# A change to a kernel

A Trainium2 kernel in raw Bass. Each change is traced through the code before it is run; then its result is given, and at the end why.

## The inputs

From the reference program:

~~~python
D_MODEL = 1024
BATCH = 1
SEQ = 256
DEPTH = 2
NORM_EPS = 1e-6
ROPE_THETA = 500000.0
A_HEADS = 4
A_HEAD_DIM = 64
A_WIDTH = A_HEADS * A_HEAD_DIM
A_DECAY_LORA = 64
A_ICLR_LORA = 64
A_GATE_LORA = 160
A_GN_EPS = 64e-5
A_SIZES = (A_WIDTH, A_WIDTH, A_WIDTH, A_DECAY_LORA, A_ICLR_LORA, A_GATE_LORA)
A_PROJ = sum(A_SIZES)
B_HEADS = 4
B_HEAD_DIM = 64
B_WIDTH = B_HEADS * B_HEAD_DIM
B_ROT_DIM = B_HEAD_DIM // 4
B_PATTERNS = ((128, 1), (512, 4), (2048, 16))
B_BLOCK = 128
B_PROJ = 3 * B_WIDTH
C_HEADS = 4
C_NOPE_DIM = 128
C_ROPE_DIM = 64
C_V_DIM = 128
C_Q_LORA = 256
C_KV_LORA = 128
C_WIDTH = C_HEADS * C_V_DIM
C_Q_BLOCK = 128
C_PROJ = C_Q_LORA + C_KV_LORA + C_ROPE_DIM
MIX_WIDTH = A_WIDTH + B_WIDTH + C_WIDTH
P_TOTAL = A_PROJ + B_PROJ + C_PROJ
D_FF = ((8 * D_MODEL + 767) // 768) * 256
HEAD_DIM = 64
MEM_HEADS = 4
MEM_WIDTH = MEM_HEADS * HEAD_DIM
SB_HEADS = (D_MODEL - MEM_WIDTH) // (2 * HEAD_DIM)
MOBA_HEADS = SB_HEADS
SB_WIDTH = SB_HEADS * HEAD_DIM
def setup_inputs(seed=0):
    out = dict(first_inputs(seed))
    for name, value in second_inputs(seed + 1).items():
        if name != "x":
            out[name + "_2"] = value
    return out
def setup_inputs(seed=0):
    import zlib
    import numpy as np
    out = dict(_drawn_inputs(seed))
    spreads = {}
    factors = {'attn_norm_g': 2.669,
     'a_decay_up': 5.286,
     'a_k_k': 7.391,
     'a_k_a': 5.259,
     'a_ln_w': 6.452,
     'a_ln_b': 5.55,
     'c_q_norm_g': 8.0,
     'c_kv_norm_g': 8.0,
     'final_norm_g': 2.668,
     'norm_g_2': 5.115,
     'mem_norm_g_2': 8.0,
     'final_norm_g_2': 2.797}
    for name, (base, spread) in spreads.items():
        noise = np.random.default_rng([zlib.crc32(name.encode()), seed]).standard_normal(out[name].shape)
        drawn = base * np.exp(spread * noise) if base else spread * noise
        out[name] = __import__('jax').numpy.asarray(drawn.astype(out[name].dtype))
    for name, factor in factors.items():
        out[name] = (out[name] * factor).astype(out[name].dtype)
    return out
~~~

## The kernel

This version passes the check below. Parts that the changes do not touch are left out, as marked.

~~~python
import math
from contextlib import ExitStack
import numpy as np
import concourse.bass as bass
from concourse import mybir
fp32 = mybir.dt.float32
f32r = mybir.dt.float32r
i32 = mybir.dt.int32
ALU = mybir.AluOpType
ACT = mybir.ActivationFunctionType
AX = mybir.AxisListType
T, D, DEPTH, P = 256, 1024, 2, 128
NT = T // P
KT = D // P
# ... lines 15 to 17 left out
HD = 64
AW = 256
# ... lines 20 to 27 left out
T_WA, T_XG, T_K, T_R, T_V, T_MISC, T_CKV, T_CQ, T_BQ, T_BK = 0, 1, 2, 4, 6, 8, 9, 10, 12, 14
N_PT = 16
# ... lines 30 to 35 left out
Q_G, Q_MU, Q_W0, Q_A0, Q_KK, Q_KA, Q_RK, Q_LW, Q_LB, Q_CQ, Q_CKV, Q_GF = 0, 8, 17, 19, 21, 23, 25, 27, 29, 31, 33, 34
N_PRM = 42
# ... lines 38 to 40 left out
    at = 0
# ... lines 42 to 53 left out
        array, at, w = CONSTS[name]
# ... lines 55 to 107 left out
    ch = p % HD
# ... lines 109 to 116 left out
class Chain:
    def __init__(self, eng, sem, own):
        self.eng, self.sem, self.own, self.count = eng, sem, own, {}
    def post(self, ins, name=None):
        name = name or self.own
        self.count[name] = self.count.get(name, 0) + 1
        ins.then_inc(self.sem(name), 1)
    def sync(self, name=None):
        name = name or self.own
        self.eng.wait_ge(self.sem(name), self.count[name])
    def __call__(self, ins, name=None):
        self.post(ins, name)
        self.sync(name)
# ... lines 130 to 157 left out
def two(ap):
    return ap.rearrange("p (j t) -> p j t", j=2)
def row_of(dram, layer, *index):
    return dram[(bass.ds(layer, 1), *index)].rearrange("a p n -> p (a n)")
class Kernel:
# ... lines 163 to 167 left out
        self.HI = self.sb("act_hi", [P, KT, T], f32r)
        self.LO = self.sb("act_lo", [P, KT, T], f32r)
        self.SS = self.sb("norm_ss", [P, 2 * NT])
        self.RS = self.sb("norm_rs", [P, 2 * NT])
        self.cst_sb = {"both": self.sb("consts_both", [P, WIDTH["both"]])}
        self.banks = [ctx.enter_context(nc.psum_tensor(f"bank{i}", [P, 512], fp32)) for i in range(8)]
    def sb(self, name, shape, dt=fp32, c=None):
        return (c or self.ctx).enter_context(self.nc.sbuf_tensor(name, shape, dt))
    def sem(self, name):
        if name not in self.sems:
            self.sems[name] = self.ctx.enter_context(self.nc.semaphore(name))
        return self.sems[name]
    def cst(self, name):
        array, at, w = CONSTS[name]
        return self.cst_sb[array][:, at:at + w]
# ... lines 183 to 195 left out
    def norm_scale(self, dve, ch, tag, src, xn, n=0):
        V, RS = self.nc.vector, self.RS[:, n:n + NT]
# ... lines 198 to 225 left out
    def mm_channel(self, st, i, bank, HI, LO):
        TE = self.nc.tensor
# ... lines 228 to 235 left out
    def mm_token(self, st, i, outs, ks, HI, LO, first, final):
        TE = self.nc.tensor
# ... lines 238 to 250 left out
class Attention:
# ... lines 252 to 266 left out
    def softmax_max(self, dve, ch, g, kt, scale, bias):
        V, nh = self.K.nc.vector, self.groups[g]
        for t in range(NT):
            n, i = kt[t], nh // 2
            dve.wait_ge(self.K.sem("scores"), NT * g + t + 1)
            for b in range(2):
                src = self.K.banks[(6 if t == 0 else 4) + b][:, 0:i * n].rearrange("p (i n) -> p i n", i=i)
                dst = self.PR[:, t, b:nh:2, 0:n]
                if bias is None:
                    ch.post(V.tensor_scalar(dst, src, scale, None, ALU.mult))
                else:
                    row = bias[t].rearrange("p (i n) -> p i n", i=1).to_broadcast([P, i, n])
                    ch.post(V.scalar_tensor_tensor(dst, src, scale, row, ALU.mult, ALU.add))
            ch.sync()
            V.tensor_reduce(self.NM[:, t, 0:nh], self.PR[:, t, 0:nh, 0:n], AX.X, ALU.max,
                            negate=True).then_inc(self.K.sem("maxes"), 1)
    def softmax_exp(self, act, g, kt):
        for t in range(NT):
            act.wait_ge(self.K.sem("maxes"), NT * g + t + 1)
            for x in range(self.groups[g]):
                pr = self.PR[:, t, x, 0:kt[t]]
                last = self.K.nc.scalar.activation(pr, pr, ACT.Exp, bias=self.NM[:, t, x:x + 1],
                                                   accum_out=self.SU[:, t, x:x + 1])
            last.then_inc(self.K.sem("exps"), 1)
    def softmax_div(self, dve, ch, g, kt):
        V, nh = self.K.nc.vector, self.groups[g]
        for t in range(NT):
            dve.wait_ge(self.K.sem("exps"), NT * g + t + 1)
            ch(V.reciprocal(self.SU[:, t, 0:nh], self.SU[:, t, 0:nh]))
            for x in range(nh):
                pr = self.PR[:, t, x, 0:kt[t]]
                last = V.tensor_scalar(pr, pr, self.SU[:, t, x:x + 1], None, ALU.mult)
            last.then_inc(self.K.sem("probs"), 1)
    def transpose(self, pe, g, kt):
        full = kt[0] == T
        for x in range(self.groups[g]):
            if x == 0:
                pe.wait_ge(self.K.sem("probs"), NT * (g + 1))
            for s in range(NT):
                for t in range(NT):
                    if s * P < kt[t]:
                        at = s * T + (t * P if s == 0 or full else 0)
                        last = self.K.nc.tensor.transpose(
                            self.K.banks[4 + x][:, at:at + P], self.PR[:, t, x, s * P:(s + 1) * P],
                            self.K.cst("ident"))
            last.then_inc(self.K.sem("probs_T"), 1)
    def copy_T(self, act, g, kt):
        w = kt[0] + kt[1]
        for x in range(self.groups[g]):
            act.wait_ge(self.K.sem("probs_T"), self.before(g) + x + 1)
            self.K.nc.scalar.activation(self.PRT[:, x, 0:w], self.K.banks[4 + x][:, 0:w],
                                        ACT.Copy).then_inc(self.K.sem("probs_T_sb"), 1)
    def values(self, pe, g, kt, value, out):
# ... lines 320 to 326 left out
        last.then_inc(self.K.sem("values"), 1)
def block_setup(K):
    nc, io, sem, RT = K.nc, K.io, K.sem, K.RT
    V = nc.vector
    with ExitStack() as c:
# ... lines 332 to 334 left out
        with nc.Block() as block:
            @block.sync
            def _(sp):
                sp.dma_start(K.cst_sb["both"][:, :], io["consts_both"]).then_inc(sem("consts_in"), 16)
# ... lines 339 to 343 left out
            def _(dve):
                ch = Chain(dve, sem, "dve_step")
# ... lines 346 to 366 left out
            def _(act):
                act.wait_ge(sem("angles"), 2)
                act.wait_ge(sem("consts_in"), 16)
                nc.scalar.activation(RT[:, :, :], RT[:, :, :], ACT.Sin, bias=K.cst("zero")).then_inc(sem("tables"), 1)
                act.wait_ge(sem("tables"), 1)
        K.clear()
def block_mix1(K, layer):
    nc, io, sem, cst, banks = K.nc, K.io, K.sem, K.cst, K.banks
    V, S, TE, G = nc.vector, nc.scalar, nc.tensor, nc.gpsimd
    HI, LO, RT = K.HI, K.LO, K.RT
    with ExitStack() as c:
# ... lines 378 to 380 left out
        PRM = K.sb("prm", [P, N_PRM], c=c)
        SML = K.sb("small_w", [P, N_SMALL], c=c)
        UP = SML[:, 0:768].rearrange("p (a c) -> p a c", a=3)
        WUQ = SML[:, 768:2304].rearrange("p (k c) -> p k c", k=2)
        WUKV = SML[:, 2304:3328]
        PJ = K.sb("proj", [P, N_PT, T], c=c)
        DV = K.sb("dil_v", [P, NT, 256], c=c)
        at = Attention(K, c, "1", [4, 4])
        DS = K.sb("shift_diff", [P, 2, T], c=c)
        OMKA = K.sb("one_minus_ka", [P, 2], c=c)
        RW = K.sb("rwkv_bufs", [P, 13, 512], c=c)
        flat = lambda i: RW[:, i, :]
        TH, SX = two(flat(0)), two(flat(1))
        SG, AA, GG = two(flat(2)), two(flat(3)), two(flat(4))
        LDT = flat(0)
        ECE = RW[:, 5:7, :].rearrange("p i (t e c) -> p i t e c", t=2, e=2)
        EN = two(flat(1))
        KK, K2, T1, T2 = two(flat(7)), two(flat(8)), two(flat(2)), two(flat(0))
# ... lines 399 to 401 left out
        YA, YB = two(flat(7)), two(flat(8))
# ... lines 403 to 411 left out
        FR = K.sb("decay_logs", [P, 2, 2, 4], c=c)
        FX = K.sb("decay_between", [P, 3, 2], c=c)
        QK = K.sb("roped", [P, 4, T], c=c)
# ... lines 415 to 421 stand in the diff
        R1, R2 = K.sb("rope_a", [P, 2, T], c=c), K.sb("rope_b", [P, 2, T], c=c)
        XN = GM[:, :, :, :].rearrange("p u e c -> p (u e c)")[:, 0:NT * D].rearrange("p (t d) -> p t d", t=NT)
        prm = lambda q, i=0: PRM[:, q + i:q + i + 1]
        unit = lambda t, h: 4 * t + h
        def rope(src, rot, f, dst, ch, name):
            ch.post(V.tensor_tensor(R1[:, :, :], src, RT[:, 2 * f:2 * f + 1, :].to_broadcast([P, 2, T]), ALU.mult))
            ch(V.tensor_tensor(R2[:, :, :], two(rot), RT[:, 2 * f + 1:2 * f + 2, :].to_broadcast([P, 2, T]), ALU.mult))
            ch(V.tensor_tensor(dst, R1[:, :, :], R2[:, :, :], ALU.add), name)
        def token_mix(dve, ch, q):
# ... lines 431 to 433 left out
            ch.post(V.tensor_tensor(DS[:, 0:n, 1:T], PJ[:, a:a + n, 0:T - 1], PJ[:, a:a + n, 1:T], ALU.subtract))
            ch(V.tensor_scalar(DS[:, 0:n, 0:1], PJ[:, a:a + n, 0:1], -1.0, None, ALU.mult))
            for x, t in enumerate(tiles):
# ... lines 437 to 483 stand in the diff
                for h in range(4):
# ... lines 485 to 487 left out
                    rhs = AR[b, i, t, :, :]
# ... lines 489 to 500 stand in the diff
                    if lv == 0:
# ... lines 502 to 504 left out
                    for x in range(4):
                        u = 4 * t + x
# ... lines 507 to 512 stand in the diff
                        u, col = 4 * t + x, slice(x * P, (x + 1) * P)
# ... lines 514 to 517 left out
            for n, (src, bank) in enumerate(((PJ[:, T_V:T_V + 2, :], 1), (KD, 3), (BD, 1))):
                if n == 2:
                    pe.wait_ge(sem("tokens"), 1)
                for t in range(NT):
                    for i in range(2):
# ... lines 523 to 528 stand in the diff
            for j in range(NJ):
# ... lines 530 to 534 left out
                for i in range(2):
                    TE.matmul(banks[0][rows, i * P:(i + 1) * P], AR[:, i, t, 0, tok], cur[:, i, :],
                              start=True, stop=False)
                    for h in (2 * i, 2 * i + 1):
# ... lines 539 to 544 stand in the diff
                                     RSB[:, h * HD:(h + 1) * HD], start=True, stop=True)
# ... lines 546 to 554 left out
                for i in range(2):
                    col = slice(i * T + j * CL, i * T + (j + 1) * CL)
                    TE.matmul(banks[3][:, col], cur[:, i, :], AR[:, i, t, 1, tok], start=True, stop=False)
                    for h in (2 * i, 2 * i + 1):
# ... lines 559 to 561 left out
                        last = TE.matmul(o, USB[:, t, h * HD:(h + 1) * HD], GM[:, unit(t, h), 3, tok],
                                         start=False, stop=True)
# ... lines 564 to 612 stand in the diff
                if j == 0:
                    act.wait_ge(sem("zeroed"), 4)
# ... lines 615 to 645 stand in the diff
                                   ALU.add), "fx_sum")
            dve.wait_ge(sem("decays"), 4)
# ... lines 648 to 653 left out
            dve.wait_ge(sem("rk_sum"), 1)
# ... lines 655 to 659 left out
            for u in range(8):
                dve.wait_ge(sem("grams"), u + 1)
# ... lines 662 to 671 stand in the diff
                g = slice(4 * t, 4 * t + 4)
                dve.wait_ge(sem("inv_prod"), n + 1)
                if n < 8:
                    ch(V.tensor_tensor(XI[:, g, :], XI[:, g, :], banks[2 * t + 1][:, :].rearrange("p (u c) -> p u c", u=4),
# ... lines 676 to 681 stand in the diff
                dve.wait_ge(sem("delta"), j + 1)
                ch(V.tensor_tensor(STM[:, :, :], banks[2][:, 0:256].rearrange("p (i c) -> p i c", i=2),
                                   cst("blk").rearrange("p (a c) -> p a c", a=1).to_broadcast([P, 2, P]), ALU.mult))
                ch(V.tensor_tensor(STM[:, :, :], STM[:, :, :], STB[j % 2][:, :, :], ALU.add))
                for i in range(2):
# ... lines 687 to 695 stand in the diff
            for i in range(2):
                ch.post(V.tensor_scalar(YA[:, i, :], YA[:, i, :], prm(Q_LW, i), prm(Q_LB, i), ALU.mult, ALU.add))
            ch.sync()
            ch(V.tensor_tensor(YA[:, :, :], YA[:, :, :], BON[:, :, :], ALU.add))
# ... lines 700 to 706 stand in the diff
                    g = slice(4 * t, 4 * t + 4)
# ... lines 708 to 716 left out
            G.memset(USB, 0.0).then_inc(sem("zeroed"), 1)
# ... lines 718 to 756 stand in the diff
                        last = TE.matmul(banks[bank][:, j * T:(j + 1) * T],
                                         WUQ[:, k, (2 * n + j) * P:(2 * n + j + 1) * P], CN[:, 1 + k, :],
                                         start=(k == 0), stop=(k == 1))
                last.then_inc(sem("lat_out"), 1)
            for j in range(2):
# ... lines 762 to 778 stand in the diff
                tok = slice(t * P, (t + 1) * P)
# ... lines 780 to 818 stand in the diff
        with nc.Block() as block:
            @block.sync
            def _(sp):
                sp.dma_start(PRM[:, :], row_of(io["prm"], layer, slice(None), slice(None))).then_inc(sem("prm_in"), 16)
                st.load(sp, 0, row_of(io["w_mix1"], layer, 0, slice(None), slice(None)))
                st.load(sp, 1, row_of(io["w_mix1"], layer, 1, slice(None), slice(None)))
                sp.dma_start(K.cst_sb["first"][:, :], io["consts_first"]).then_inc(sem("consts_in"), 16)
                sp.dma_start(SML[:, :], row_of(io["small"], layer, slice(None), slice(None))).then_inc(sem("small_in"), 16)
# ... lines 827 to 829 left out
            def _(pe):
                K.norm_transpose(pe, "", XN)
                pe.wait_ge(sem("h_lo"), KT)
                for q in range(C_IN1):
# ... lines 834 to 836 left out
                    bank = banks[4 + q % 4]
                    if q < C_IN1 - 1:
# ... lines 839 to 849 stand in the diff
                    K.mm_token(st, C_IN1 + q, [[banks[2 * n + t][:, :]] for t in range(NT)],
# ... lines 851 to 856 stand in the diff
                act.wait_ge(sem("prm_in"), 16)
                K.norm_hi(act, "", PRM[:, Q_G:Q_G + KT], HI)
                for q in range(C_IN1):
                    act.wait_ge(st.chunk_used, q + 1)
# ... lines 861 to 869 stand in the diff
            def _(dve):
                ch = Chain(dve, sem, "dve_step")
# ... lines 872 to 875 left out
                K.norm_lo(dve, "", PRM[:, Q_G:Q_G + KT], HI, LO)
                for q in range(C_IN1):
# ... lines 878 to 887 stand in the diff
# ... lines 888 to 892 left out
            def _(pool):
                pool.wait_ge(sem("consts_in"), 16)
                rwkv_pool(pool)
        K.clear()
def block_ffn(K, layer):
    nc, io, sem, cst, banks = K.nc, K.io, K.sem, K.cst, K.banks
    V, S, TE = nc.vector, nc.scalar, nc.tensor
    HI, LO = K.HI, K.LO
    with ExitStack() as c:
# ... lines 902 to 931 left out
        def load(sp):
            sp.dma_start(GF[:, :], row_of(io["prm"], layer, slice(None), slice(Q_GF, Q_GF + KT))).then_inc(sem("g_in"), 16)
            for i in range(N):
                st.load(sp, i, row_of(io["w_ffn"], layer, i, slice(None), slice(None)))
        with nc.Block() as block:
            @block.sync
            def _(sp):
# ... lines 939 to 963 left out
            def hi_T(act, b):
                for q in range(FBLOCKS[b] // T):
                    n = 2 * b + q
                    act.wait_ge(sem("gated_T"), n + 1)
                    S.activation(GHI[:, 4 * b + 2 * q:4 * b + 2 * q + 2, :], two(banks[6 + q][:, :]),
                                 ACT.Copy).then_inc(sem("gated_hi"), 1)
            def lo_T(dve, b):
                for q in range(FBLOCKS[b] // T):
                    dve.wait_ge(sem("gated_hi"), 2 * b + q + 1)
                    k = slice(4 * b + 2 * q, 4 * b + 2 * q + 2)
                    V.tensor_tensor(GLO[:, k, :], two(banks[6 + q][:, :]), GHI[:, k, :].bitcast(fp32),
                                    ALU.subtract).then_inc(sem("gated_lo"), 1)
# ... lines 976 to 993 left out
                                                 bias=cst("zero")).then_inc(sem("gate_used"), 1)
# ... lines 995 to 1036 left out
    nc, sem, X = K.nc, K.sem, K.X
# ... lines 1038 to 1060 left out
def block_mix2(K, layer):
    nc, io, sem, cst, banks = K.nc, K.io, K.sem, K.cst, K.banks
    V, S, TE, G = nc.vector, nc.scalar, nc.tensor, nc.gpsimd
    HI, LO = K.HI, K.LO
# ... lines 1065 to 1070 left out
        PRM = K.sb("prm2", [P, 2 * KT], c=c)
# ... lines 1072 to 1077 left out
        PJ = K.sb("proj2", [P, N_PT2, T], c=c)
        PV = K.sb("proj2_v", [P, 3, NT, 256], c=c)
        at = Attention(K, c, "2", [4, 2, 4])
# ... lines 1081 to 1116 left out
            ch = Chain(act, sem, "act_step")
# ... lines 1118 to 1127 left out
                S.activation(LL[:, h, :], LL[:, h, :], ACT.Exp, bias=cst("zero")).then_inc(sem("sb_w"), 1)
# ... lines 1129 to 1155 left out
                          start=True, stop=True).then_inc(sem("turned"), 1)
            pe.wait_ge(sem("roped"), 3)
# ... lines 1158 to 1176 left out
                dve.wait_ge(sem("turned"), i + 1)
# ... lines 1178 to 1181 left out
                ch(V.tensor_tensor(src, R1[:, :, :], R2[:, :, :], ALU.add), "roped")
# ... lines 1183 to 1186 left out
                dve.wait_ge(sem("values"), g + 1)
# ... lines 1188 to 1226 left out
                pe.wait_ge(sem("consts_in"), 16)
# ... lines 1228 to 1252 left out
                             bias=cst("zero")).then_inc(sem("gates"), 1)
# ... lines 1254 to 1270 left out
                dve.wait_ge(sem("consts_in"), 16)
# ... lines 1272 to 1282 left out
                pool.wait_ge(sem("consts_in"), 16)
# ... lines 1284 to 1300 left out
    layers, k, _ = w.shape
# ... lines 1302 to 1325 left out
    parts, at = [], 0
# ... lines 1327 to 1337 left out
    prm = [a["attn_norm_g"], mu, a["a_w0"], a["a_a0"], a["a_k_k"], a["a_k_a"], a["a_r_k"].reshape(DEPTH, AW),
           a["a_ln_w"], a["a_ln_b"], a["c_q_norm_g"], a["c_kv_norm_g"], a["ffn_norm_g"]]
# ... lines 1340 to 1378 left out
~~~

## The check

Each version is built for the chip and then run in the instruction-level simulator with its race detector on. The run must end, and the outputs must be finite and agree with the reference within bounds. A version can fail by a data race, a semaphore race, a deadlock, NaN or inf, wrong values, a read of memory that it has not written, or a refusal by the build. The simulator fills memory that was never written with NaN and refuses most reads of bytes that still belong to an earlier tile.

## Change 1, to the kernel above

~~~diff
--- before.py
+++ after.py
@@ -415,7 +415,7 @@
         CN = QK[:, 0:3, :]
         CQN = PJ[:, T_K:T_K + 4, :]
         CKN = PJ[:, T_BQ:T_BQ + 4, :]
-        CQR = PJ[:, T_V:T_V + 2, :]
+        CQR = PJ[:, T_CQ:T_CQ + 2, :]
         CKR = PJ[:, T_WA:T_WA + 2, :]
         CV = K.sb("lat_v", [P, NT, 512], c=c)
         SQ = CV[:, :, :].rearrange("p t c -> p (t c)")[:, 0:768].rearrange("p (j t) -> p j t", j=3)
@@ -437,47 +437,53 @@
                 ch.post(V.scalar_tensor_tensor(PJ[:, t, :], DS[:, x, :], prm(Q_MU, t), PJ[:, t, :],
                                                ALU.mult, ALU.add), "mixed")
             ch.sync("mixed")
-        def rwkv_pe(pe):
-            pe.wait_ge(sem("small_in"), 16)
-            pe.wait_ge(sem("lora_in"), 1)
-            for i in range(2):
-                last = TE.matmul(banks[0][:, i * T:(i + 1) * T], UP[0:64, 0, i * P:(i + 1) * P],
-                                 TH[0:64, 0, :], start=True, stop=True)
-            last.then_inc(sem("lora_out"), 1)
-            for i in range(2):
-                last = TE.matmul(banks[1][:, i * T:(i + 1) * T], UP[64:128, 0, i * P:(i + 1) * P],
-                                 PJ[64:128, T_WA, :], start=True, stop=True)
-            last.then_inc(sem("lora_out"), 1)
-            pe.wait_ge(sem("xg_sig"), 2)
-            for i in range(2):
-                for s in range(2):
-                    last = TE.matmul(banks[2][:, i * T:(i + 1) * T], UP[:, 1 + s, i * P:(i + 1) * P],
-                                     SX[:, s, :], start=(s == 0), stop=(s == 1))
-            last.then_inc(sem("lora_out"), 1)
-            pe.wait_ge(sem("sigmoids"), 2)
-            for t in range(NT):
+        def rwkv_pe_prep(pe, q):
+            if q == 5:
+                pe.wait_ge(sem("small_in"), 16)
+                pe.wait_ge(sem("lora_in"), 1)
                 for i in range(2):
-                    last = TE.transpose(banks[3][:, (2 * t + i) * P:(2 * t + i + 1) * P],
-                                        SG[:, i, t * P:(t + 1) * P], cst("ident"))
-            last.then_inc(sem("z_T"), 1)
-            pe.wait_ge(sem("sigmoids"), 4)
-            pe.wait_ge(sem("gate_out"), 1)
-            pe.wait_ge(sem("z_T_sb"), 1)
-            for i in range(2):
+                    last = TE.matmul(banks[0][:, i * T:(i + 1) * T], UP[0:64, 0, i * P:(i + 1) * P],
+                                     TH[0:64, 0, :], start=True, stop=True)
+                last.then_inc(sem("lora_out"), 1)
+                for i in range(2):
+                    last = TE.matmul(banks[1][:, i * T:(i + 1) * T], UP[64:128, 0, i * P:(i + 1) * P],
+                                     PJ[64:128, T_WA, :], start=True, stop=True)
+                last.then_inc(sem("lora_out"), 1)
+                pe.wait_ge(sem("xg_sig"), 2)
+                for i in range(2):
+                    for s in range(2):
+                        last = TE.matmul(banks[2][:, i * T:(i + 1) * T], UP[:, 1 + s, i * P:(i + 1) * P],
+                                         SX[:, s, :], start=(s == 0), stop=(s == 1))
+                last.then_inc(sem("lora_out"), 1)
+            if q == 6:
+                pe.wait_ge(sem("sigmoids"), 2)
                 for t in range(NT):
-                    w = LDT[:, (2 * t + i) * P:(2 * t + i + 1) * P]
-                    last = TE.matmul(banks[i][:, t * T:(t + 1) * T], w, cst("cum"), start=True, stop=True)
-                last.then_inc(sem("decay_sums"), 1)
-            for i in range(2):
-                for t in range(NT):
-                    w = LDT[:, (2 * t + i) * P:(2 * t + i + 1) * P]
-                    last = TE.matmul(banks[2][:, (2 * i + t) * 4:(2 * i + t + 1) * 4], w, cst("cumf"),
-                                     start=True, stop=True)
-            last.then_inc(sem("chunk_sums"), 1)
-            pe.wait_ge(sem("kk_sq"), 1)
-            TE.matmul(banks[3][:, :], cst("blk"), T1[:, :, :], start=True, stop=True).then_inc(sem("kk_ss"), 1)
-            pe.wait_ge(sem("rk"), 2)
-            TE.matmul(banks[3][:, :], cst("blk"), T1[:, :, :], start=True, stop=True).then_inc(sem("rk_sum"), 1)
+                    for i in range(2):
+                        last = TE.transpose(banks[3][:, (2 * t + i) * P:(2 * t + i + 1) * P],
+                                            SG[:, i, t * P:(t + 1) * P], cst("ident"))
+                last.then_inc(sem("z_T"), 1)
+            if q == 7:
+                pe.wait_ge(sem("sigmoids"), 4)
+                pe.wait_ge(sem("gate_out"), 1)
+                pe.wait_ge(sem("z_T_sb"), 1)
+                for i in range(2):
+                    for t in range(NT):
+                        w = LDT[:, (2 * t + i) * P:(2 * t + i + 1) * P]
+                        last = TE.matmul(banks[i][:, t * T:(t + 1) * T], w, cst("cum"), start=True, stop=True)
+                    last.then_inc(sem("decay_sums"), 1)
+                for i in range(2):
+                    for t in range(NT):
+                        w = LDT[:, (2 * t + i) * P:(2 * t + i + 1) * P]
+                        last = TE.matmul(banks[2][:, (2 * i + t) * 4:(2 * i + t + 1) * 4], w, cst("cumf"),
+                                         start=True, stop=True)
+                last.then_inc(sem("chunk_sums"), 1)
+                pe.wait_ge(sem("kk_sq"), 1)
+                TE.matmul(banks[3][:, :], cst("blk"), T1[:, :, :], start=True, stop=True).then_inc(sem("kk_ss"), 1)
+            if q == 8:
+                pe.wait_ge(sem("rk"), 2)
+                pe.wait_ge(sem("kk_norm"), 1)
+                TE.matmul(banks[3][:, :], cst("blk"), T1[:, :, :], start=True, stop=True).then_inc(sem("rk_sum"), 1)
+        def rwkv_pe(pe, beside):
             pe.wait_ge(sem("decay_logs"), 1)
             pe.wait_ge(sem("bonus"), 1)
             for t in range(NT):
@@ -489,12 +495,14 @@
                     TE.matmul(banks[h][:, 0:256], KD[b, i, t * P:(t + 1) * P], rhs, start=True, stop=True)
                     TE.matmul(banks[h][:, 256:512], BD[b, i, t * P:(t + 1) * P], rhs,
                               start=True, stop=True).then_inc(sem("grams"), 1)
+            next(beside, None)
             for t in range(NT):
                 pe.wait_ge(sem("inv_y0"), t + 1)
                 pe.wait_ge(sem("grams_sb"), 8)
                 for x in range(4):
                     last = TE.transpose(banks[2 * t][:, x * P:(x + 1) * P], YI[:, 4 * t + x, :], cst("ident"))
                 last.then_inc(sem("x_T"), 1)
+            next(beside, None)
             for lv in range(5):
                 for t in range(NT):
                     pe.wait_ge(sem("inv_n"), 2 * lv + t + 1)
@@ -507,6 +515,7 @@
                         last = TE.matmul(banks[2 * t][:, x * P:(x + 1) * P], NI[:, u, :], XI[:, u, :],
                                          start=True, stop=True)
                     last.then_inc(sem("t_prod"), 1)
+                next(beside, None)
                 for t in range(NT):
                     pe.wait_ge(sem("inv_t"), 2 * lv + t + 1)
                     for x in range(4):
@@ -523,6 +532,7 @@
                         last = TE.transpose(banks[bank][:, (2 * t + i) * P:(2 * t + i + 1) * P],
                                             src[:, i, t * P:(t + 1) * P], cst("ident"))
                 last.then_inc(sem("tokens_T"), 1)
+            next(beside, None)
             pe.wait_ge(sem("tokens"), 3)
             pe.wait_ge(sem("zeroed"), 4)
             pe.wait_ge(sem("inv_y"), 10)
@@ -539,6 +549,7 @@
                         last = TE.matmul(banks[0][rows, h * HD:(h + 1) * HD], GM[:, unit(t, h), 0, tok],
                                          VT[:, t, h * HD:(h + 1) * HD], start=False, stop=(h % 2 == 1))
                 last.then_inc(sem("rhs_sum"), 1)
+                next(beside, None)
                 pe.wait_ge(sem("rhs"), j + 1)
                 for h in range(4):
                     last = TE.matmul(banks[1][rows, h * HD:(h + 1) * HD], YI[:, unit(t, h), tok],
@@ -564,49 +575,60 @@
                 last.then_inc(sem("y_sum"), 1)
             pe.wait_ge(sem("y"), 1)
             TE.matmul(banks[0][:, :], cst("blk"), YA[:, :, :], start=True, stop=True).then_inc(sem("y_mean"), 1)
+            next(beside, None)
             pe.wait_ge(sem("y_sq"), 1)
             TE.matmul(banks[1][:, :], cst("blk"), YB[:, :, :], start=True, stop=True).then_inc(sem("y_var"), 1)
-        def rwkv_act(act):
-            ch = Chain(act, sem, "act_step")
-            act.wait_ge(sem("mixed"), 9)
-            ch.post(S.activation(TH[0:64, 0, :], PJ[0:64, T_WA, :], ACT.Tanh, bias=cst("zero")[0:64, :]), "lora_in")
-            ch.post(S.activation(SX[:, 0, :], PJ[:, T_XG, :], ACT.Sigmoid, bias=cst("zero")), "xg_sig")
-            ch.post(S.activation(SX[:, 1, :], PJ[:, T_MISC, :], ACT.Sigmoid, bias=cst("zero")), "xg_sig")
-            for n, dst in enumerate((SG, AA)):
-                act.wait_ge(sem("lora_out"), n + 1)
+        def rwkv_act_prep(act, ch, q):
+            if q == 4:
+                act.wait_ge(sem("mixed"), 9)
+                act.wait_ge(sem("consts_in"), 16)
+                ch.post(S.activation(TH[0:64, 0, :], PJ[0:64, T_WA, :], ACT.Tanh, bias=cst("zero")[0:64, :]), "lora_in")
+                ch.post(S.activation(SX[:, 0, :], PJ[:, T_XG, :], ACT.Sigmoid, bias=cst("zero")), "xg_sig")
+                ch.post(S.activation(SX[:, 1, :], PJ[:, T_MISC, :], ACT.Sigmoid, bias=cst("zero")), "xg_sig")
+            if q == 5:
+                for n, dst in enumerate((SG, AA)):
+                    act.wait_ge(sem("lora_out"), n + 1)
+                    for i in range(2):
+                        ch.post(S.activation(dst[:, i, :], banks[n][:, i * T:(i + 1) * T], ACT.Sigmoid,
+                                             bias=prm((Q_W0, Q_A0)[n], i)), "sigmoids")
+                act.wait_ge(sem("lora_out"), 3)
+                ch.post(S.activation(GG[:, :, :], two(banks[2][:, :]), ACT.Copy), "gate_out")
+            if q == 6:
+                act.wait_ge(sem("z_T"), 1)
+                ch.post(S.activation(LDT, banks[3][:, :], ACT.Copy), "z_T_sb")
+            if q == 7:
                 for i in range(2):
-                    ch.post(S.activation(dst[:, i, :], banks[n][:, i * T:(i + 1) * T], ACT.Sigmoid,
-                                         bias=prm((Q_W0, Q_A0)[n], i)), "sigmoids")
-            act.wait_ge(sem("lora_out"), 3)
-            ch.post(S.activation(GG[:, :, :], two(banks[2][:, :]), ACT.Copy), "gate_out")
-            act.wait_ge(sem("z_T"), 1)
-            ch.post(S.activation(LDT, banks[3][:, :], ACT.Copy), "z_T_sb")
-            for i in range(2):
-                act.wait_ge(sem("decay_sums"), i + 1)
-                bank = banks[i][:, :].rearrange("p (t e c) -> p t e c", t=2, e=2)
-                ch.post(S.activation(ECE[:, i, :, :, :], bank, ACT.Exp, bias=cst("zero")), "decays")
-                ch.post(S.activation(EN[:, i, :].rearrange("p (t c) -> p t c", t=2), bank[:, :, 0, :],
-                                     ACT.Exp, scale=-1.0, bias=cst("zero")), "decays")
-            act.wait_ge(sem("chunk_sums"), 1)
-            ch.post(S.activation(FR[:, :, :, :], banks[2][:, 0:16].rearrange("p (i t f) -> p i t f", i=2, t=2),
-                                 ACT.Copy), "decay_logs")
-            act.wait_ge(sem("kk_ss"), 1)
-            ch.post(S.activation(T2[:, :, :], two(banks[3][:, :]), ACT.Sqrt, bias=cst("zero")), "kk_norm")
+                    act.wait_ge(sem("decay_sums"), i + 1)
+                    bank = banks[i][:, :].rearrange("p (t e c) -> p t e c", t=2, e=2)
+                    ch.post(S.activation(ECE[:, i, :, :, :], bank, ACT.Exp, bias=cst("zero")), "decays")
+                    ch.post(S.activation(EN[:, i, :].rearrange("p (t c) -> p t c", t=2), bank[:, :, 0, :],
+                                         ACT.Exp, scale=-1.0, bias=cst("zero")), "decays")
+                act.wait_ge(sem("chunk_sums"), 1)
+                ch.post(S.activation(FR[:, :, :, :], banks[2][:, 0:16].rearrange("p (i t f) -> p i t f", i=2, t=2),
+                                     ACT.Copy), "decay_logs")
+                act.wait_ge(sem("kk_ss"), 1)
+                ch.post(S.activation(T2[:, :, :], two(banks[3][:, :]), ACT.Sqrt, bias=cst("zero")), "kk_norm")
+        def rwkv_act(act, ch, beside):
             act.wait_ge(sem("fx_sum"), 3)
             ch.post(S.activation(FX[:, :, :], FX[:, :, :], ACT.Exp, bias=cst("zero")), "fx")
+            next(beside, None)
             for t in range(NT):
                 act.wait_ge(sem("x_T"), t + 1)
                 ch.post(S.activation(XI[:, 4 * t:4 * t + 4, :], banks[2 * t][:, :].rearrange("p (u c) -> p u c", u=4),
                                      ACT.Copy), "inv_x0")
+            next(beside, None)
             for n in range(10):
                 t = n % 2
                 act.wait_ge(sem("t_prod"), n + 1)
                 ch.post(S.activation(TI[:, 4 * t:4 * t + 4, :], banks[2 * t][:, :].rearrange("p (u c) -> p u c", u=4),
                                      ACT.Copy), "inv_t")
+                if t == 1:
+                    next(beside, None)
             act.wait_ge(sem("t_prod"), 10)
             for n, (dst, bank) in enumerate(((VT, 1), (KTT, 3), (BTT, 1))):
                 act.wait_ge(sem("tokens_T"), n + 1)
                 ch.post(S.activation(dst, two(banks[bank][:, :]), ACT.Copy), "tokens")
+            next(beside, None)
             for j in range(NJ):
                 t, rows = j // 2, slice(64 * (j % 2), 64 * (j % 2) + 64)
                 act.wait_ge(sem("rhs_sum"), j + 1)
@@ -615,31 +637,40 @@
                 ch.post(S.activation(RSB[rows, :], banks[0][rows, 0:256], ACT.Copy), "rhs")
                 act.wait_ge(sem("u_sum"), j + 1)
                 ch.post(S.activation(USB[rows, t, :], banks[1][rows, 0:256], ACT.Copy, scale=-1.0), "u")
+                next(beside, None)
             act.wait_ge(sem("y_sum"), NJ)
             ch.post(S.activation(YA[:, :, :], two(banks[3][:, :]), ACT.Copy), "y")
+            next(beside, None)
+        def rwkv_act_end(act, ch):
             act.wait_ge(sem("y_var"), 1)
             ch.post(S.activation(YB[:, :, :], two(banks[1][:, :]), ACT.Sqrt, scale=1.0 / HD, bias=cst("gn_eps")), "y_std")
             act.wait_ge(sem("ya_out"), 1)
             ch.post(S.activation(HI[:, 0:2, :], YA[:, :, :], ACT.Copy), "ya_hi")
-        def rwkv_dve(dve, ch):
-            ch(V.tensor_scalar(OMKA[:, :], PRM[:, Q_KA:Q_KA + 2], -1.0, 1.0, ALU.mult, ALU.add))
-            for i in range(2):
-                ch.post(V.tensor_scalar(KK[:, i, :], PJ[:, T_K + i, :], prm(Q_KK, i), None, ALU.mult))
-            ch.sync()
-            dve.wait_ge(sem("z_T"), 1)
-            ch(V.tensor_tensor(T1[:, :, :], KK[:, :, :], KK[:, :, :], ALU.mult), "kk_sq")
-            dve.wait_ge(sem("kk_norm"), 1)
-            ch(V.tensor_scalar(T2[:, :, :], T2[:, :, :], 1e-12, None, ALU.max))
-            ch(V.reciprocal(T2[:, :, :], T2[:, :, :]))
-            ch(V.tensor_tensor(KK[:, :, :], KK[:, :, :], T2[:, :, :], ALU.mult))
-            dve.wait_ge(sem("sigmoids"), 4)
-            for i in range(2):
-                ch.post(V.tensor_scalar(T1[:, i, :], AA[:, i, :], prm(Q_KA, i), OMKA[:, i:i + 1], ALU.mult, ALU.add))
-            ch.sync()
-            ch(V.tensor_tensor(K2[:, :, :], PJ[:, T_K:T_K + 2, :], T1[:, :, :], ALU.mult))
-            for i in range(2):
-                ch.post(V.scalar_tensor_tensor(T1[:, i, :], PJ[:, T_R + i, :], prm(Q_RK, i), K2[:, i, :],
-                                               ALU.mult, ALU.mult), "rk")
+        def rwkv_dve_prep(dve, ch, q):
+            if q == 5:
+                dve.wait_ge(sem("consts_in"), 16)
+                ch(V.tensor_scalar(OMKA[:, :], PRM[:, Q_KA:Q_KA + 2], -1.0, 1.0, ALU.mult, ALU.add))
+                for i in range(2):
+                    ch.post(V.tensor_scalar(KK[:, i, :], PJ[:, T_K + i, :], prm(Q_KK, i), None, ALU.mult))
+                ch.sync()
+            if q == 6:
+                dve.wait_ge(sem("z_T"), 1)
+                ch(V.tensor_tensor(T1[:, :, :], KK[:, :, :], KK[:, :, :], ALU.mult), "kk_sq")
+            if q == 7:
+                dve.wait_ge(sem("kk_ss"), 1)
+                dve.wait_ge(sem("sigmoids"), 4)
+                for i in range(2):
+                    ch.post(V.tensor_scalar(T1[:, i, :], AA[:, i, :], prm(Q_KA, i), OMKA[:, i:i + 1], ALU.mult, ALU.add))
+                ch.sync()
+                ch(V.tensor_tensor(K2[:, :, :], PJ[:, T_K:T_K + 2, :], T1[:, :, :], ALU.mult))
+                for i in range(2):
+                    ch.post(V.scalar_tensor_tensor(T1[:, i, :], PJ[:, T_R + i, :], prm(Q_RK, i), K2[:, i, :],
+                                                   ALU.mult, ALU.mult), "rk")
+                dve.wait_ge(sem("kk_norm"), 1)
+                ch(V.tensor_scalar(T2[:, :, :], T2[:, :, :], 1e-12, None, ALU.max))
+                ch(V.reciprocal(T2[:, :, :], T2[:, :, :]))
+                ch(V.tensor_tensor(KK[:, :, :], KK[:, :, :], T2[:, :, :], ALU.mult))
+        def rwkv_dve(dve, ch, beside):
             dve.wait_ge(sem("decay_logs"), 1)
             for j in range(3):
                 ch(V.tensor_tensor(FX[:, j, :], FR[:, :, j // 2, 2 + j % 2], FR[:, :, (j + 1) // 2, (j + 1) % 2],
@@ -662,10 +693,12 @@
                 ch.post(V.tensor_tensor(GM[:, u, :, :].rearrange("p (a e) c -> p a (e c)", a=2), two(banks[u % 4][:, :]),
                                         mask, ALU.mult), "grams_sb")
             ch.sync("grams_sb")
+            next(beside, None)
             for t in range(NT):
                 g = slice(4 * t, 4 * t + 4)
                 ch(V.tensor_tensor(YI[:, g, :], GM[:, g, 2, :], bc4(cst("lev")[:, 0:P]), ALU.mult))
                 ch(V.tensor_tensor(YI[:, g, :], bc4(cst("ident")), YI[:, g, :], ALU.subtract), "inv_y0")
+            next(beside, None)
             dve.wait_ge(sem("inv_x0"), 2)
             for n in range(10):
                 t = n % 2
@@ -676,6 +709,9 @@
                                        ALU.subtract))
                 ch(V.tensor_tensor(YI[:, g, :], YI[:, g, :], banks[2 * t][:, :].rearrange("p (u c) -> p u c", u=4),
                                    ALU.subtract), "inv_y")
+                if t == 1:
+                    next(beside, None)
+            next(beside, None)
             dve.wait_ge(sem("fx"), 1)
             dve.wait_ge(sem("zeroed"), 4)
             for j in range(NJ - 1):
@@ -687,9 +723,12 @@
                     ch.post(V.tensor_scalar(STB[(j + 1) % 2][:, i, :], STM[:, i, :], FX[:, j, i:i + 1], None,
                                             ALU.mult), "state")
                 ch.sync("state")
+                next(beside, None)
+            next(beside, None)
             dve.wait_ge(sem("y_mean"), 1)
             ch(V.scalar_tensor_tensor(YA[:, :, :], two(banks[0][:, :]), -1.0 / HD, YA[:, :, :], ALU.mult, ALU.add))
             ch(V.tensor_tensor(YB[:, :, :], YA[:, :, :], YA[:, :, :], ALU.mult), "y_sq")
+            next(beside, None)
             dve.wait_ge(sem("y_std"), 1)
             ch(V.reciprocal(YB[:, :, :], YB[:, :, :]))
             ch(V.tensor_tensor(YA[:, :, :], YA[:, :, :], YB[:, :, :], ALU.mult))
@@ -700,7 +739,7 @@
             dve.wait_ge(sem("gate_out"), 1)
             ch(V.tensor_tensor(YA[:, :, :], YA[:, :, :], GG[:, :, :], ALU.mult), "ya_out")
             dve.wait_ge(sem("ya_hi"), 1)
-            ch(V.tensor_tensor(LO[:, 0:2, :], YA[:, :, :], HI[:, 0:2, :].bitcast(fp32), ALU.subtract), "mix_lo")
+            ch(V.tensor_tensor(LO[:, 0:2, :], YA[:, :, :], HI[:, 0:2, :].bitcast(fp32), ALU.subtract), "ya_lo")
         def rwkv_pool(pool):
             for lv in range(5):
                 for t in range(NT):
@@ -718,39 +757,30 @@
             G.memset(STB[1], 0.0).then_inc(sem("zeroed"), 1)
         bc4 = lambda ap: ap.rearrange("p (u c) -> p u c", u=1).to_broadcast([P, 4, P])
         DIL_KT, DIL_BIAS = [P, T], [cst("dil")[:, 0:P], cst("dil")[:, P:P + T]]
-        def dilated_pe(pe):
+        LAT_KT, LAT_BIAS = [P, T], [cst("causal")[:, P:T], cst("causal")]
+        LAT_SCALE = (128 + 64) ** -0.5
+        def attention_pe(pe):
             pe.wait_ge(sem("projected"), C_IN1)
             for n, a in enumerate((T_BQ, T_BK)):
                 TE.matmul(banks[4 + n][:, :], cst("rotb"), PJ[:, a:a + 2, :], start=True, stop=True).then_inc(sem("turned"), 1)
+            yield
             pe.wait_ge(sem("roped"), 2)
             rows = lambda x: slice(64 * (x % 2), 64 * (x % 2) + 64)
             at.scores(0, DIL_KT, lambda o, x, t, n: TE.matmul(
                 o, QK[rows(x), x // 2, t * P:(t + 1) * P], QK[rows(x), 2 + x // 2, 0:n], start=True, stop=True))
+            yield
+            yield
             at.transpose(pe, 0, DIL_KT)
+            yield
             at.values(pe, 0, DIL_KT, lambda x, s: DV[:, s, x * HD:(x + 1) * HD],
                       lambda x: banks[4][rows(x), (x // 2) * T:(x // 2 + 1) * T])
-        def dilated_dve(dve, ch):
-            for n, a in enumerate((T_BQ, T_BK)):
-                dve.wait_ge(sem("turned"), n + 1)
-                rope(PJ[:, a:a + 2, :], banks[4 + n][:, :], 0, QK[:, 2 * n:2 * n + 2, :], ch, "roped")
-            at.softmax_max(dve, ch, 0, DIL_KT, HD ** -0.5, DIL_BIAS)
-            at.softmax_div(dve, ch, 0, DIL_KT)
-            dve.wait_ge(sem("yb_hi"), 1)
-            ch(V.tensor_tensor(LO[:, 2:4, :], two(banks[4][:, :]), HI[:, 2:4, :].bitcast(fp32), ALU.subtract), "mix_lo")
-        def dilated_act(act):
-            at.softmax_exp(act, 0, DIL_KT)
-            at.copy_T(act, 0, DIL_KT)
-            act.wait_ge(sem("values"), 1)
-            S.activation(HI[:, 2:4, :], two(banks[4][:, :]), ACT.Copy).then_inc(sem("yb_hi"), 1)
-        LAT_KT, LAT_BIAS = [P, T], [cst("causal")[:, P:T], cst("causal")]
-        LAT_SCALE = (128 + 64) ** -0.5
-        def latent_pe(pe):
+            yield
             pe.wait_ge(sem("lat_sq"), 1)
             TE.matmul(banks[5][:, 0:T], cst("ones"), SQ[:, 0, :], start=True, stop=True)
             TE.matmul(banks[5][:, T:2 * T], cst("ones"), SQ[:, 1, :], start=True, stop=False)
             TE.matmul(banks[5][:, T:2 * T], cst("ones"), SQ[:, 2, :], start=False, stop=True).then_inc(sem("lat_ss"), 1)
+            yield
             pe.wait_ge(sem("lat_norm"), 3)
-            pe.wait_ge(sem("mix_lo"), 2)
             for n, bank in enumerate((6, 7, 4)):
                 for j in range(2):
                     for k in range(2):
@@ -762,17 +792,22 @@
                 last = TE.matmul(banks[5][:, j * T:(j + 1) * T], cst("dup")[:, j * P:(j + 1) * P],
                                  PJ[:, T_MISC, :], start=True, stop=True)
             last.then_inc(sem("lat_out"), 1)
+            yield
             for n in range(2):
+                pe.wait_ge(sem("lat_sb"), n + 1)
                 for j in range(2):
-                    last = TE.matmul(banks[n][:, j * T:(j + 1) * T], WUKV[:, (2 * n + j) * P:(2 * n + j + 1) * P],
+                    last = TE.matmul(banks[6 + n][:, j * T:(j + 1) * T], WUKV[:, (2 * n + j) * P:(2 * n + j + 1) * P],
                                      CN[:, 0, :], start=True, stop=True)
                 last.then_inc(sem("lat_out"), 1)
-            for t in range(NT):
-                TE.matmul(banks[2 + t][:, :], CN[:, 0, t * P:(t + 1) * P], WUKV[:, 512:1024],
-                          start=True, stop=True).then_inc(sem("lat_out"), 1)
             for n, src in enumerate((CQR, CKR)):
                 pe.wait_ge(sem("lat_sb"), 3 + n)
                 TE.matmul(banks[4 + n][:, :], cst("rotc"), src, start=True, stop=True).then_inc(sem("lat_turned"), 1)
+            yield
+            for t in range(NT):
+                pe.wait_ge(sem("lat_sb"), 5 + t)
+                TE.matmul(banks[6 + t][:, :], CN[:, 0, t * P:(t + 1) * P], WUKV[:, 512:1024],
+                          start=True, stop=True).then_inc(sem("lat_out"), 1)
+            yield
             pe.wait_ge(sem("lat_roped"), 2)
             pe.wait_ge(sem("lat_sb"), 8)
             def score(o, x, t, n):
@@ -780,39 +815,75 @@
                 TE.matmul(o, CQN[:, x, tok], CKN[:, x, 0:n], start=True, stop=False)
                 return TE.matmul(o, CQR[:, x // 2, tok], CKR[:, x % 2, 0:n], start=False, stop=True)
             at.scores(1, LAT_KT, score)
+            yield
+            yield
             at.transpose(pe, 1, LAT_KT)
+            yield
             at.values(pe, 1, LAT_KT, lambda x, s: CV[:, s, x * P:(x + 1) * P],
                       lambda x: banks[4 + x // 2][:, (x % 2) * T:(x % 2 + 1) * T])
-        def latent_dve(dve, ch):
+        def attention_dve(dve, ch):
+            for n, a in enumerate((T_BQ, T_BK)):
+                dve.wait_ge(sem("turned"), n + 1)
+                rope(PJ[:, a:a + 2, :], banks[4 + n][:, :], 0, QK[:, 2 * n:2 * n + 2, :], ch, "roped")
+            yield
+            at.softmax_max(dve, ch, 0, DIL_KT, HD ** -0.5, DIL_BIAS)
+            yield
+            at.softmax_div(dve, ch, 0, DIL_KT)
+            yield
+            yield
+            dve.wait_ge(sem("yb_hi"), 1)
+            ch(V.tensor_tensor(LO[:, 2:4, :], two(banks[4][:, :]), HI[:, 2:4, :].bitcast(fp32), ALU.subtract), "yb_lo")
             ch(V.tensor_tensor(SQ, PJ[:, T_CKV:T_CKV + 3, :], PJ[:, T_CKV:T_CKV + 3, :], ALU.mult), "lat_sq")
+            yield
             dve.wait_ge(sem("lat_rms"), 2)
             ch(V.reciprocal(R1[:, :, :], R1[:, :, :]))
             for j, q in enumerate((Q_CKV, Q_CQ, Q_CQ + 1)):
                 ch.post(V.scalar_tensor_tensor(CN[:, j, :], PJ[:, T_CKV + j, :], prm(q), R1[:, min(j, 1), :],
                                                ALU.mult, ALU.mult), "lat_norm")
+            yield
+            yield
             for n, src in enumerate((CQR, CKR)):
                 dve.wait_ge(sem("lat_turned"), n + 1)
                 rope(src, banks[4 + n][:, :], 1, src, ch, "lat_roped")
+            yield
+            yield
             at.softmax_max(dve, ch, 1, LAT_KT, LAT_SCALE, LAT_BIAS)
+            yield
             at.softmax_div(dve, ch, 1, LAT_KT)
+            yield
+            yield
             for i in range(2):
                 dve.wait_ge(sem("yc_hi"), i + 1)
                 ch(V.tensor_tensor(LO[:, 4 + 2 * i:6 + 2 * i, :], two(banks[4 + i][:, :]),
-                                   HI[:, 4 + 2 * i:6 + 2 * i, :].bitcast(fp32), ALU.subtract), "mix_lo")
-        def latent_act(act):
+                                   HI[:, 4 + 2 * i:6 + 2 * i, :].bitcast(fp32), ALU.subtract), "yc_lo")
+        def attention_act(act):
+            yield
+            yield
+            at.softmax_exp(act, 0, DIL_KT)
+            yield
+            at.copy_T(act, 0, DIL_KT)
+            yield
+            act.wait_ge(sem("values"), 1)
+            S.activation(HI[:, 2:4, :], two(banks[4][:, :]), ACT.Copy).then_inc(sem("yb_hi"), 1)
+            yield
             act.wait_ge(sem("lat_ss"), 1)
             for j, n in ((0, 128), (1, 256)):
                 S.activation(R1[:, j, :], banks[5][:, j * T:(j + 1) * T], ACT.Sqrt, scale=1.0 / n,
                              bias=cst("eps")).then_inc(sem("lat_rms"), 1)
-            act.wait_ge(sem("mix_lo"), 2)
-            for n, (dst, bank) in enumerate(((CQN[:, 0:2, :], 6), (CQN[:, 2:4, :], 7), (CQR, 4), (CKR, 5),
-                                             (CKN[:, 0:2, :], 0), (CKN[:, 2:4, :], 1),
-                                             (CV[:, 0, :], 2), (CV[:, 1, :], 3))):
+            yield
+            outs = ((CQN[:, 0:2, :], 6), (CQN[:, 2:4, :], 7), (CQR, 4), (CKR, 5),
+                    (CKN[:, 0:2, :], 6), (CKN[:, 2:4, :], 7), (CV[:, 0, :], 6), (CV[:, 1, :], 7))
+            for n, (dst, bank) in enumerate(outs):
                 act.wait_ge(sem("lat_out"), n + 1)
                 src = banks[bank][:, :] if n >= 6 else two(banks[bank][:, :])
                 S.activation(dst, src, ACT.Copy).then_inc(sem("lat_sb"), 1)
+                if n in (3, 5, 7):
+                    yield
+            yield
             at.softmax_exp(act, 1, LAT_KT)
+            yield
             at.copy_T(act, 1, LAT_KT)
+            yield
             act.wait_ge(sem("values"), 2)
             for i in range(2):
                 S.activation(HI[:, 4 + 2 * i:6 + 2 * i, :], two(banks[4 + i][:, :]), ACT.Copy).then_inc(sem("yc_hi"), 1)
@@ -839,11 +910,14 @@
                         K.mm_channel(st, q, bank, HI, LO)
                     else:
                         K.mm_token(st, q, [[bank[:, 0:256]], [bank[:, 256:512]]], range(KT), HI, LO, True, True)
-                pe.wait_ge(sem("consts_in"), 16)
-                rwkv_pe(pe)
-                dilated_pe(pe)
-                latent_pe(pe)
-                pe.wait_ge(sem("mix_lo"), 4)
+                    rwkv_pe_prep(pe, q)
+                beside = attention_pe(pe)
+                rwkv_pe(pe, beside)
+                for _ in beside:
+                    pass
+                pe.wait_ge(sem("yb_lo"), 1)
+                pe.wait_ge(sem("yc_lo"), 2)
+                pe.wait_ge(sem("ya_lo"), 1)
                 for q in range(C_OUT):
                     n, half_k = q // 2, q % 2
                     st.arrived(pe, C_IN1 + q)
@@ -851,6 +925,7 @@
                                range(4 * half_k, 4 * half_k + 4), HI, LO, half_k == 0, half_k == 1)
             @block.scalar
             def _(act):
+                ch = Chain(act, sem, "act_step")
                 K.norm_squares(act, "", K.X, XN)
                 st.split_hi(act, 0)
                 st.split_hi(act, 1)
@@ -861,9 +936,12 @@
                     dst = PJ[:, 2 * q:2 * q + 2, :] if q < C_IN1 - 1 else DV[:, :, :]
                     S.activation(dst, two(banks[4 + q % 4][:, :]), ACT.Copy).then_inc(sem("projected"), 1)
                     st.split_hi(act, q + 2)
-                rwkv_act(act)
-                dilated_act(act)
-                latent_act(act)
+                    rwkv_act_prep(act, ch, q)
+                beside = attention_act(act)
+                rwkv_act(act, ch, beside)
+                for _ in beside:
+                    pass
+                rwkv_act_end(act, ch)
                 for q in range(C_IN1 + 2, N):
                     st.split_hi(act, q)
             @block.vector
@@ -878,10 +956,11 @@
                     if q <= T_MISC // 2:
                         token_mix(dve, ch, q)
                     st.split_lo(dve, q + 2)
-                dve.wait_ge(sem("consts_in"), 16)
-                rwkv_dve(dve, ch)
-                dilated_dve(dve, ch)
-                latent_dve(dve, ch)
+                    rwkv_dve_prep(dve, ch, q)
+                beside = attention_dve(dve, ch)
+                rwkv_dve(dve, ch, beside)
+                for _ in beside:
+                    pass
                 for q in range(C_IN1 + 2, N):
                     st.split_lo(dve, q)
                 for n in range(2):
~~~

### Trace

1. The hunks in diff order.
   - `CQR` moves from PJ tiles 6-7 (`T_V`) to tiles 10-11 (`T_CQ`).
   - `rwkv_pe` is split: a prep part runs per chunk q=5..8 (banks 0-3; new wait `kk_norm`), and a main part takes `next(beside, None)` calls.
   - `rwkv_act` is split into prep (q=4..7), main and end.
   - `rwkv_dve` is split into prep (q=5..7) and main. The q=7 order changes: `rk` comes before the KK normalisation.
   - `mix_lo` becomes `ya_lo`, `yb_lo` and `yc_lo`.
   - `dilated_*` and `latent_*` become the generators `attention_pe/dve/act`. The latent products use banks 4-7 only, and the `mix_lo` ≥ 2 waits are removed.
   - The block bodies call prep per chunk, then main with the generator, then drain the generator.

2. Prep on all engines: can a wait starve?
   - ACT q=4 waits `mixed` 9. DVE posts these in `token_mix` for q ≤ 4, and none of its prep precedes q=5.
   - PE q=5 waits `lora_in` and `xg_sig` from ACT q=4. ACT q=5 waits `lora_out` 1..3 from PE q=5.
   - PE q=6 waits `sigmoids` 2 from ACT q=5. ACT and DVE at q=6 wait `z_T`.
   - PE q=7 needs `z_T_sb` (ACT q=6) and `kk_sq` (DVE q=6). ACT and DVE at q=7 wait `kk_ss`.
   - PE q=8 waits `rk` 2 and `kk_norm` 1.
   Each producer stands earlier on its own queue, so no cycle appears.

3. Prep aliases. `T1` and `SG` are both flat(2). DVE squares into T1 after `z_T`, so the transposes of SG have finished. At q=7 DVE rewrites T1 after `kk_ss`, so the PE read of the squares is over. `T2`, `LDT` and `TH` are flat(0); ACT writes T2 after `kk_ss`, which PE posts after the cum products. Bank 3 is rewritten by the rk sum only after `kk_norm`, hence after ACT's Sqrt read. The projection uses `banks[4 + q % 4]` and prep uses 0-3. These places hold.

4. PE `next` calls numbered by hand: 1 after grams, 2 after `x_T`, 3..7 after `t_prod` of lv=0..4, 8 after the token transposes, 9..12 in the j loop (FX holds three factors between chunks, so NJ=4), 13 after `y_mean`. PE segments: 1 `turned`, 2 scores, 3 empty, 4 transpose, 5 values, 6 `lat_ss`, 7 `lat_out` 1..4, 8 `lat_out` 5-6 and `lat_turned`, 9 `lat_out` 7-8, 10 scores, 11 empty, 12 transpose, 13 values.

5. ACT calls: 1 after `fx`, 2 after `inv_x0`, 3..7 after n=1,3,5,7,9, 8 after tokens, 9..12 per j, 13 after `y`. Its segments: 3 exp, 4 `copy_T`, 5 `yb_hi`, 6 `lat_rms`, 7 outputs 0..3, 8 outputs 4-5, 9 outputs 6-7, 11 exp, 12 `copy_T`, 13 `yc_hi`. DVE segments: 1 rope, 2 max, 3 div, 5 `yb_lo` and `lat_sq`, 6 `lat_norm`, 8 rope, 10 max, 11 div, 13 `yc_lo`.

6. Does the interleaving deadlock?
   - First trips: DVE 2 waits scores from PE 2, which follows `x_T`, which needs `inv_y0`; DVE posted that before its call 2.
   - Middle: PE 6 waits `lat_sq` (DVE 5, after n=5), which waits `yb_hi` (ACT 5, after `t_prod` 6), which needs values (PE 5). PE 7 waits `lat_norm` (DVE 6), which waits `lat_rms` (ACT 6), which waits `lat_ss` (PE 6).
   - Late: PE 12 at j=3 waits probs from DVE 11 after j=2, which needs exps from ACT 11 after `u` of j=2. PE 13 follows `y_mean`, and DVE 13 waits `yc_hi` from ACT 13.
   All point backwards, so no hang is found.

7. Banks 4-7 of the attention parts. Bank 4 holds the dilated values; DVE reads it for `yb_lo` before posting `lat_sq`, and PE rewrites it only after `lat_norm`. Bank 5 (`lat_ss`) is read by ACT before `lat_rms`, hence before `lat_norm`. Banks 6 and 7 are rewritten behind `pe.wait_ge(sem("lat_sb"), n + 1)` and then `5 + t`. RWKV's printed banks stay within 0-3. The collision rule of the Trainium skill's PSUM page (two engines, same bank and quadrant) is met here.

8. PJ reuse, now that the latent part no longer follows RWKV. `CKN` is tiles 12-15: the rope reads end before scores. `CKR` is tiles 0-1: the lora and gate reads end in prep. `CQR` is tiles 10-11: DVE reads them for `lat_norm`, which PE waits for before `lat_out` 3, so ACT's write is ordered.

9. `CQN = PJ[:, T_K:T_K + 4, :]` is tiles 4,5,6,7, and T_V = 6, so `CQN[:, 2:4, :]` is exactly `PJ[:, T_V:T_V + 2, :]`. Is V still needed when ACT writes it? ACT segment 7 comes after `inv_t` number 10 and before ACT's token copies: it waits `lat_out` 2 and writes tiles 6-7 from bank 7. PE posts `lat_out` 2 in segment 7, right after `t_prod` 10.

10. On PE the V read comes later. After segment 7, PE waits `inv_t` 9 and 10, issues the last level's `inv_prod`, leaves the lv loop, and only then transposes `(PJ[:, T_V:T_V + 2, :], 1)` for `tokens_T` 1. So the increment that releases the write precedes the read in PE order.

11. Could another wait order them? `inv_t` 10 is posted by ACT before segment 7, so PE seeing it says nothing about the CQN copy. The printed `tokens` ≥ 1 wait applies to n == 2 only, after V. The first `lat_sb` wait is in PE segment 8, after all the token transposes. ACT's wait on `tokens_T` comes after its segment 7. Lines 514 to 517 are left out, within the level loop's product; what is printed gives no edge. Engines run independently, synchronised only by semaphores (the Trainium skill's architecture page), so ACT's write and PE's read are concurrent.

12. Other readers of tiles 4-7: K is read by DVE into KK and K2 in prep, done earlier; the V of the bonus is covered by PE's `bonus` wait before grams. Only the transpose is exposed. The old order of the parts, with all of RWKV ahead of the latent part on PE and on ACT, kept this apart, and it is gone.

13. HI/LO tiles 2-7 are written while RWKV runs, but the projections that read them have finished by `projected` C_IN1. The output matmuls wait `yb_lo` 1, `yc_lo` 2 and `ya_lo` 1, all posted in those counts.

14. Weighing: the build and the semaphore order look sound. The unordered pair, ACT writing `CQN[:, 2:4, :]` against PE transposing `T_V`, exists on every schedule. Wrong values would follow, since V is probably overwritten first, but the race detector should meet the conflict first. The forecast is a data race on PJ tiles 6-7.

Verdict before the run: it fails with a data race (chance of passing: 5 in 100).

### Result

The version passed the check.

## Why change 1 passed

A near version failed with a data race:

~~~text
PsumBankConflict: PSUM bank conflict (core 0): PE WRITE(bank3) and the earlier Activation READ(bank3) both use PSUM bank 3, partitions 0-31, and nothing orders them: the earlier instruction is Activation instruction #45 and engine PE is only synchronized with Activation instructions through #39.
Prior Instruction I-1358 : ACT Activation wait:S[kk_ss]>=1 out=[dt.float32@rwkv_bufs_set:[[6656, 128], [1, 512]]] in=[dt.float32@bank3_set:[[512, 128], [1, 512]], dt.float32@consts_both_set+768:[[772, 128], [1, 1]], 1, 0] func=ActivationFunctionType.Sqrt  update:S[kk_norm]++1
[cut]
~~~

From that version to this one:

~~~diff
--- before.py
+++ after.py
@@ -482,4 +482,5 @@
             if q == 8:
                 pe.wait_ge(sem("rk"), 2)
+                pe.wait_ge(sem("kk_norm"), 1)
                 TE.matmul(banks[3][:, :], cst("blk"), T1[:, :, :], start=True, stop=True).then_inc(sem("rk_sum"), 1)
         def rwkv_pe(pe, beside):
~~~

The easiest place to break is bank 3 in prep, because the change reorders DVE. In the kernel before change 1 DVE waited for `kk_norm`, which ACT's Sqrt posts after reading bank 3, before it formed `rk`. PE's wait for `rk` 2 therefore also implied that the Sqrt had finished. At q=7 the new code posts `rk` first and waits for `kk_norm` afterwards, so `rk` no longer says anything about the Sqrt.

The line `pe.wait_ge(sem("kk_norm"), 1)` at q=8 restores the edge directly: ACT increments `kk_norm` once, on the Sqrt itself. Without that line the near version reports PE's write of bank 3 against Activation #45, with PE synchronised only through #39. The prior instruction printed, I-1358, waits `kk_ss` and updates `kk_norm`: it is that Sqrt. The message does not print the PE instruction; the rk product is the likely one, since the versions differ only in its wait.

The deciding rule is from the PSUM page: two engines on one bank and quadrant need ordering. The message enforces the same rule. No chip run is shown.

The other risk is `CQR`. Its new place, tiles 10-11, keeps ACT's latent write off V in tiles 6-7, which PE transposes later. The variant with `CQR` left on V is not run.

The trace in hindsight. Step 9 went wrong. It read `CQN = PJ[:, T_K:T_K + 4, :]` as tiles 4,5,6,7. The printed constants give T_K = 2, T_R = 4 and T_V = 6, so CQN is tiles 2-5 and `CQN[:, 2:4, :]` is the R tiles 4-5. It never touches V. Matching the name list to `0, 1, 2, 4, 6, 8, 9, 10, 12, 14` one by one would have shown this.

Steps 10 and 11 argued correctly that ACT's segment 7 is unordered with the V transpose, but for a buffer that is not there. That argument would fit the old `CQR` on T_V, the hazard hunk 1 avoids. Steps 12 and 14 inherit the error: step 12 places K inside tiles 4-7, though K is tiles 2-3, and it leaves out the printed reader of R, DVE's `rk` in prep. The second forecast fault, wrong V values, is absent.

Step 3 had already closed the real risk, bank 3, with the right wait.

To carry over. When work is interleaved or reordered so that a wait moves behind the increment that carried it, check each PSUM bank reuse for a wait that, directly or through another engine, still implies that its last reader has finished. Before claiming that two slices overlap, resolve both from the printed constants.
